# A change to a kernel

A Trainium2 kernel in Tile for eight cores. Each change is traced through the code before it is run; then its result is given, and at the end why.

## The inputs

From the reference program:

~~~python
D_MODEL = 2048
BATCH = 1
SEQ = 256
DEPTH = 1
PLE_DIM = 256
R_HEADS = 16
R_HEAD = 64
R_WIDTH = R_HEADS * R_HEAD
DECAY_LORA = 64
AAA_LORA = 64
GATE_LORA = 160
R_GN_EPS = 64e-5
RWKV_COLS = 3 * R_WIDTH + DECAY_LORA + AAA_LORA + GATE_LORA
M_HEADS = 8
M_QK = 64
M_V = 128
M_WIDTH = M_HEADS * M_V
CONV_K = 4
CHUNK = 128
M_NORM_EPS = 1e-6
MLSTM_COLS = 2 * M_HEADS * M_QK + 2 * M_WIDTH + 2 * M_HEADS
GATE_COLS = 2 * D_MODEL
IN_COLS = RWKV_COLS + MLSTM_COLS + GATE_COLS
N_GROUPS = 4
EXPERTS_PER_GROUP = 8
N_EXPERTS = N_GROUPS * EXPERTS_PER_GROUP
TOP_K = 2
D_EXPERT = 512
MOE_BLOCK = 128
LN_EPS = 1e-5
ALPHA = (2 * DEPTH) ** 0.25
BETA = (8 * DEPTH) ** -0.25
kernel_name = 'hybrid_rwkv7_mlstm_hmoe_block'
F32 = jnp.float32
~~~

The reference program's inputs, by name, type and shape, before any split over the cores:

~~~text
x: bfloat16 [1, 256, 2048]
p: bfloat16 [1, 1, 256, 256]
w_in: bfloat16 [1, 2048, 10544]
mu_shift: bfloat16 [1, 3360]
w0: bfloat16 [1, 1024]
w_w2: bfloat16 [1, 64, 1024]
a0: bfloat16 [1, 1024]
w_a2: bfloat16 [1, 64, 1024]
w_g2: bfloat16 [1, 160, 1024]
k_k: bfloat16 [1, 1024]
k_a: bfloat16 [1, 1024]
r_k: bfloat16 [1, 16, 64]
lnx_w: bfloat16 [1, 1024]
lnx_b: bfloat16 [1, 1024]
conv_w: bfloat16 [1, 4, 1024]
conv_b: bfloat16 [1, 1024]
i_bias: bfloat16 [1, 8]
f_bias: bfloat16 [1, 8]
mh_w: bfloat16 [1, 1024]
b_gate: bfloat16 [1, 4096]
w_br: bfloat16 [1, 1024, 2048]
w_bm: bfloat16 [1, 1024, 2048]
w_out: bfloat16 [1, 2048, 2048]
ln1_w: bfloat16 [1, 2048]
ln1_b: bfloat16 [1, 2048]
w_rg: bfloat16 [1, 2048, 4]
b_rg: bfloat16 [1, 4]
w_re: bfloat16 [1, 2048, 32]
b_re: bfloat16 [1, 32]
w_gate: bfloat16 [1, 32, 2048, 512]
w_up: bfloat16 [1, 32, 2048, 512]
w_down: bfloat16 [1, 32, 512, 2048]
w_pg: bfloat16 [1, 2048, 2048]
w_ple: bfloat16 [1, 256, 2048]
ln2_w: bfloat16 [1, 2048]
ln2_b: bfloat16 [1, 2048]
~~~

## The kernel

This version passes the check below. Parts that the changes do not touch are left out, as marked.

~~~python
import math
import contextlib
import concourse.bass as bass
import concourse.tile as tile
from concourse import mybir
F32 = mybir.dt.float32
BF = mybir.dt.bfloat16
U8 = mybir.dt.uint8
I32 = mybir.dt.int32
ACT = mybir.ActivationFunctionType
ALU = mybir.AluOpType
AX = ("core_a", "core_b", "hbm")
RG = [list(range(8))]
ALPHA = 2.0 ** 0.25
CDEC = 0.5 * math.exp(-0.5)
CAP = 64
NR = 17
def input_shard_spec():
    return {
        "w_w2": (None, None, AX), "w_a2": (None, None, AX), "w_g2": (None, None, AX),
        "w0": (None, AX), "a0": (None, AX), "k_k": (None, AX), "k_a": (None, AX),
        "lnx_w": (None, AX), "lnx_b": (None, AX), "r_k": (None, AX, None),
        "i_bias": (None, AX), "f_bias": (None, AX), "mh_w": (None, AX),
        "w_br": (None, None, AX), "w_bm": (None, None, AX), "w_out": (None, None, AX),
        "w_pg": (None, None, AX), "w_ple": (None, None, AX),
        "w_gate": (None, AX, None, None), "w_up": (None, AX, None, None),
        "w_down": (None, AX, None, None),
    }
def kernel(tc, ins, outs):
    nc = tc.nc
    V, S, G, PE, SY = nc.vector, nc.scalar, nc.gpsimd, nc.tensor, nc.sync
# ... lines 32 to 36 left out
    with es:
        P = es.enter_context(tc.sbuf_pool(name="pers", bufs=1))
        RW = es.enter_context(tc.sbuf_pool(name="ring", bufs=11))
        PS = es.enter_context(tc.psum_pool(name="ps", bufs=4))
        QS = es.enter_context(tc.psum_pool(name="qs", bufs=2))
        GS = es.enter_context(tc.psum_pool(name="gs", bufs=2))
        esA = contextlib.ExitStack()
        W = esA.enter_context(tc.sbuf_pool(name="stage1", bufs=1))
        W2 = esA.enter_context(tc.sbuf_pool(name="stage1r", bufs=2))
        _n = [0]
        def ps(shape, dt=F32, pool=None):
            _n[0] += 1
            if pool is not None:
                return pool.tile(shape, dt, tag="q", name=f"ps{_n[0]}")
            return PS.tile(shape, dt, tag="ps", name=f"ps{_n[0]}")
        def sb(shape, dt, name, pool=P, tag=None):
            if tag:
                return pool.tile(shape, dt, name=name, tag=tag)
            return pool.tile(shape, dt, name=name)
        moe_ring = [None, 0]
        def ring(n=4096):
            _n[0] += 1
            if moe_ring[0] is not None:
                c = moe_ring[1]
                moe_ring[1] += 1
                if c in (10, 11, 22, 23):
                    return moe_ring[0].tile([128, n], BF, tag="w2", name=f"rw{_n[0]}")
            return RW.tile([128, n], BF, tag="w", name=f"rw{_n[0]}")
        def tt(out, a, b, op, eng=V):
            return eng.tensor_tensor(out=out, in0=a, in1=b, op=op)
        def ts(out, a, s1, s2, o0, o1=None, eng=V):
            if o1 is None:
                return eng.tensor_scalar(out=out, in0=a, scalar1=s1, scalar2=None, op0=o0)
            return eng.tensor_scalar(out=out, in0=a, scalar1=s1, scalar2=s2, op0=o0, op1=o1)
        def stt(out, a, s, b, o0, o1):
            return V.scalar_tensor_tensor(out=out, in0=a, scalar=s, in1=b, op0=o0, op1=o1)
        def act(out, in_, func, bias=None, scale=None):
            kw = {}
            if bias is not None:
                kw["bias"] = bias
            if scale is not None:
                kw["scale"] = scale
            return S.activation(out=out, in_=in_, func=func, **kw)
        def mm(out, lhsT, rhs, start, stop):
            PE.matmul(out, lhsT, rhs, start=start, stop=stop)
        nhalf = sb([128, 4], F32, "nhalf")
        V.memset(nhalf[:], -0.5)
        def rsqrt(name, out, x, n, eps, op=ALU.add, pool=None):
            xe = sb([128, n], F32, name + "xe", pool or W)
            ts(xe[:], x, eps, None, op)
            return tt(out, xe[:], nhalf[:, 0:n], ALU.pow, G)
        w_in = ins["w_in"]
        warm = sb([128, 4], F32, "warm")
        act(warm[:], nhalf[:], ACT.Tanh)
        idn = sb([128, 128], BF, "idn")
        G.memset(idn[:], 1.0)
        G.affine_select(out=idn[:], in_=idn[:], pattern=[[-1, 128]], compare_op=ALU.is_equal, fill=0.0, base=0, channel_multiplier=1)
        io_t = sb([128, 256], I32, "io_t", W)
        io_s = sb([128, 128], I32, "io_s", W, tag="t_ios")
# ... lines 96 to 114 left out
        G.dma_start(out=prow2[4:5, :].rearrange("k (a c) -> k a c", a=2), in_=ins["conv_b"][:, :].rearrange("k (a b) -> k a b", a=2)[:, :, ds(pid_g * 64, 64)])
        G.dma_start(out=prow2[5:6, :], in_=ins["r_k"][0].rearrange("h k -> (h k)").unsqueeze(0))
        for q in range(2):
            G.dma_start(out=prow2[6 + 2 * q:8 + 2 * q, :], in_=ins["b_gate"][0, ds(pid_g * 256 + 2048 * q, 256)].rearrange("(j c) -> j c", j=2))
# ... lines 119 to 124 left out
        def rowb(name, src, n):
            t = sb([128, n], BF, name)
            G.dma_start(out=t[:], in_=src.partition_broadcast(128))
            return t
        mhw = rowb("mhw", ins["mh_w"][0, :], 128)
        lnxw = rowb("lnxw", ins["lnx_w"][0, :], 128)
        lnxb = rowb("lnxb", ins["lnx_b"][0, :], 128)
        def wcols(dst, col, n, q=4):
            for j in range(0, 16, q):
                SY.dma_start(out=dst[:, j:j + q, :], in_=w_in[0, j * 128:(j + q) * 128, ds(col, n)].rearrange("(j p) c -> p j c", p=128))
        LW = 288
        wgi = sb([128, 16, 65], BF, "wgi", W)
# ... lines 137 to 161 left out
        for q in range(2):
            r_ = ring()[:].rearrange("p (j c) -> p j c", c=256)
            wg.append(r_)
        for q in (1, 0):
            wcols(wg[q], pid * 256 + 6448 + 2048 * q, 256, 4)
# ... lines 167 to 184 left out
        for jg in range(4):
            for t in range(2):
# ... lines 187 to 189 left out
                (V.tensor_copy if t else S.copy)(out=xT[:, 4 * jg:4 * jg + 4, t * 128:(t + 1) * 128], in_=p[:])
        iot2 = sb([128, 256], F32, "iot")
        iot = iot2[:, 0:128]
        bits = sb([1, 4], F32, "bits")
        for e in range(4):
            V.memset(bits[:, e:e + 1], float(1 << e))
        ios = sb([128, 128], F32, "ios", W, tag="t_io2")
        V.tensor_copy(out=iot2[:], in_=io_t[:])
        V.tensor_copy(out=ios[:], in_=io_s[:])
        idf = sb([128, 128], F32, "idf")
# ... lines 200 to 219 left out
        msk = sb([128, 2, 128], U8, "msk", W)
        stt(msk[:, 0, :], xr[:], 1.0, ltm[:], ALU.is_equal, ALU.mult)
        ts(msk[:, 1, :], kx[:], 1.0, None, ALU.is_equal)
        stp = sb([128, 3, 128], BF, "stp", W)
        for q in range(3):
# ... lines 225 to 228 left out
        MT0 = sb([128, 2, 2, 128], BF, "MT0", W)
        V.tensor_copy(out=MM0[:].rearrange("p c h t -> p (c h) t"), in_=idn[:].unsqueeze(1).to_broadcast([128, 4, 128]))
        V.tensor_copy(out=MT0[:].rearrange("p c h t -> p (c h) t"), in_=idn[:].unsqueeze(1).to_broadcast([128, 4, 128]))
        ET = sb([128, 2, 3, 2, 128], BF, "ET", W)
        T3 = sb([128, 2, 3, 2, 128], BF, "T3", W)
        KR = sb([128, 2, 2, 2, 128], BF, "KR", W)
# ... lines 235 to 237 left out
        def busy(n, after):
            p = ps([128, 512], pool=QS)
            with tc.issue_after(after.ins):
                for _ in range(n):
                    mm(p[:], idn[:], wpl[:].rearrange("p a b -> p (a b)"), True, True)
        def proj(w, c0, n, pool=None, after=None):
            if after is not None:
                with tc.issue_after(after.ins):
                    return proj(w, c0, n, pool)
            p = ps([n, 256], pool=pool)
            for j in range(16):
                wj = w[j // 8][:, j % 8, c0:c0 + n] if isinstance(w, list) else w[:, j, c0:c0 + n]
                last_mm[0] = PE.matmul(p[:], wj, xT[:, j, :], start=j == 0, stop=j == 15)
            return p
        def shift(name, p, mu, om_, n, odt=F32):
            rot = name in ("wa", "g1", "g2")
            zp = sb([n, 257], F32, name + "zp", W2, tag="zp")
            V.memset(zp[:, 0:1], 0.0)
            act(zp[:, 1:257], p, ACT.Copy, scale=mu)
            z = sb([n, 256], odt, name + "z", W2 if rot else W, tag="zt" if rot else None)
            stt(z[:], p, om_, zp[:, 0:256], ALU.mult, ALU.add)
            return z
        def shifti(name, p, i, odt=F32):
            return shift(name, p[:], cols[:, i:i + 1], omu[:, i:i + 1], 128, odt)
        pkp = proj(wkk, 0, 128)
        pcol = ps([128, 9], BF, pool=QS)
# ... lines 264 to 286 left out
        rnt = sb([128, 4], F32, "rnt", W)
        pow_k = rsqrt("rk", rnt[:], pn[:], 4, 1e-24, ALU.max)
        with tc.issue_after(pow_k.ins):
            xc = sb([128, 2, 256], F32, "xc", tag="xc")
# ... lines 291 to 302 left out
        rnx = sb([128, 4, 64], F32, "rnx", W, tag="t_rnx")
        V.tensor_copy(out=rnx[:], in_=rnt[:].unsqueeze(2).to_broadcast([128, 4, 64]))
        Q = sb([128, 257], F32, "Q", W)
        V.memset(Q[:, 0:1], 0.0)
# ... lines 307 to 328 left out
        def c2(a):
            return a.rearrange("p (c t) -> p c t", c=2)
        LT = [sb([128, 2, 128], BF, f"LT{c}", W) for c in range(2)]
        for c in range(2):
# ... lines 333 to 342 left out
            act(LT[c][:], pls[:], ACT.Copy)
            V.copy_predicated(out=MM0[:, c], mask=msk[:, 0, :].unsqueeze(1).to_broadcast([128, 2, 128]), data=pl[:])
            tt(ET[:, c, 0], LT[c][:], stp[:, 0, :].unsqueeze(1).to_broadcast([128, 2, 128]), ALU.mult)
            V.copy_predicated(out=MT0[:, c], mask=msk[:, 1, :].unsqueeze(1).to_broadcast([128, 2, 128]), data=LT[c][:])
            for lv in (1, 2):
                tt(ET[:, c, lv], LT[c][:], stp[:, lv, :].unsqueeze(1).to_broadcast([128, 2, 128]), ALU.mult, G)
        MM = [MM0[:, c] for c in range(2)]
        MT = [MT0[:, c] for c in range(2)]
# ... lines 351 to 420 left out
        BK = sb([128, 2, 128], BF, "BK", W)
# ... lines 422 to 425 left out
        for c in range(2):
            sl = slice(c * 128, (c + 1) * 128)
            for q0, n, lhs, r in ((0, 1, Bn, KR[:, c, 1].rearrange("p b t -> p (b t)")), (1, 2, Kn, KR[:, c].rearrange("p a b t -> p (a b t)"))):
                p = ps([128, n, 2, 128], pool=QS)
                mm(p[:].rearrange("p a b t -> p (a b t)"), lhs[:, sl], r, True, True)
                if c == 0:
                    for a in range(n):
                        tt(T3[:, c, q0 + a], p[:, a], cmask[:, (q0 + a) % 2, :].unsqueeze(1).to_broadcast([128, 2, 128]), ALU.mult)
                else:
                    S.copy(out=T3[:, c, q0:q0 + n], in_=p[:])
# ... lines 436 to 446 left out
        bv = sb([128, 2, 2, 64], F32, "bv", W)
        tt(bv[:], vT[:].rearrange("p t (h c) -> p t h c", h=2), bon[:].unsqueeze(3).to_broadcast([128, 2, 2, 64]), ALU.mult, G)
        bvf = bv[:].rearrange("p t a b -> p t (a b)")
        tt(bvf, bvf, lnxb[:].unsqueeze(1).to_broadcast([128, 2, 128]), ALU.add, G)
        yps = []
        for c in range(2):
# ... lines 453 to 463 left out
            U = sb([128, 2, 64], BF, f"U{c}", W)
# ... lines 465 to 473 left out
            for h in range(2):
# ... lines 475 to 478 left out
                mm(yp[:, h, :], T3[:, c, 0, h, :], U[:, h, :], False, True)
            yps.append(yp)
        ifbf = sb([1, 2], F32, "ifbf", W)
        with tc.issue_after(last_v.ins):
# ... lines 483 to 525 left out
        act(mk_[:], ct[64:128, :], ACT.Copy, scale=0.0625)
        pg = ps([128, 2, 128], pool=QS)
        for t in range(2):
            mm(pg[:, t, :], sg1[:, t * 128:(t + 1) * 128], wgg[:, 0, :], True, False)
            mm(pg[:, t, :], sg2[:, t * 128:(t + 1) * 128], wgg[0:32, 1, :], False, True)
        lwg = sb([128, 2, 128], F32, "lwg", W)
        bvg = sb([128, 2, 128], F32, "bvg", W)
        tt(lwg[:], pg[:], lnxw[:].unsqueeze(1).to_broadcast([128, 2, 128]), ALU.mult)
        tt(bvg[:], pg[:], bvf, ALU.mult)
        yTr = [sb([128, 128], BF, f"yTr{t}") for t in range(2)]
        for t in range(2):
# ... lines 537 to 562 left out
        def bcast(i, every, mine, **kw):
            n = cc.remote_dma_broadcast_einops(every, mine, remote_sem=cc.sems[i], **kw)
            sent = nc.cur_bb.bb.instructions[-1]
            cc.wait_inc(cc.sems[i], n, acquire=[every])
            return sent
        for t in range(2):
            sent_y = bcast(1 + t, yra[t], yTr[t][:], repeat="R p t -> S p R t")
# ... lines 570 to 594 left out
        for s_, t0_, n in ((0, 0, 256), (1, 128, 128)):
            ex = sb([128, n], F32, f"ex{s_}", W, tag="t_av" if s_ == 0 else "t_io3")
            act(ex[:], pM[:, t0_:t0_ + n], ACT.Exp, bias=gcol[:, 0, s_:s_ + 1], scale=-1.0)
            G.affine_select(out=ex[:, 0:128], in_=ex[:, 0:128], pattern=[[1, 128]], compare_op=ALU.is_ge, fill=0.0, base=0, channel_multiplier=-1)
            exs.append(ex)
        ST = sb([128, 3, 128], BF, "ST", W)
        for s_, t0_, n, o in ((0, 0, 256, 0), (1, 128, 128, 2)):
# ... lines 602 to 639 left out
        W = es.enter_context(tc.sbuf_pool(name="stage2", bufs=1, reuse_waits="tile"))
# ... lines 641 to 689 left out
        wrb = sb([128, 16, NR], BF, "wrb", W)
        tt(wrb[:], wrs[:], l1[:, 1, :].unsqueeze(2).to_broadcast([128, 16, NR]), ALU.mult)
        tt(wrs[:], wrs[:], l1[:, 0, :].unsqueeze(2).to_broadcast([128, 16, NR]), ALU.mult)
        prc = ps([128, 2, NR], pool=QS)
        for q, w_ in ((0, wrb), (1, wrs)):
# ... lines 695 to 729 left out
        OH = sb([128, 2, 4, CAP], BF, "OH", W)
        OHw = sb([128, 2, 4, CAP], BF, "OHw", W)
        OHT = sb([128, 2, 256], BF, "OHT", W)
        own = sb([128, 2, 4], F32, "own", W)
# ... lines 734 to 739 left out
        t8 = sb([128, 2, 8], F32, "t8", W)
        rk = sb([128, 2, 4], F32, "rk", W)
        pple = [ps([128, 256], pool=GS) for _ in range(2)]
        def ple(t, a):
            for j in range(16):
                mm(pple[a][:, t * 128:(t + 1) * 128], wpg[:, j, a * 128:(a + 1) * 128], x1T[:, j, t * 128:(t + 1) * 128], j == 0, j == 15)
        prt = ps([128, 2, NR], pool=QS)
        prk = ps([128, 2, 4], pool=QS)
        for t in range(2):
# ... lines 749 to 751 left out
            pow_l = rsqrt(f"l1r{t}", l1r[:, t:t + 1], mv[:, t, 1:2], 1, 1e-5, pool=W)
            for q in range(4):
                p = ps([128, 4, 128], BF)
                for j in range(4):
                    PE.transpose(p[:, j, :], x1a[:, t, 2 * q + j // 2, (j % 2) * 64:(j % 2) * 64 + 64].bitcast(BF), idn[:])
                last_cp = (V.tensor_copy if q % 2 else S.copy)(out=x1T[:, 4 * q:4 * q + 4, t * 128:(t + 1) * 128], in_=p[:])
            for j in range(16):
                last_rt = PE.matmul(prt[:, t, :], x1T[:, j, t * 128:(t + 1) * 128], wrs[:, j, :], start=j == 0, stop=j == 15)
            with tc.issue_after(last_rt.ins):
                ple(0, t)
            with tc.issue_after(last_cp.ins):
                ts(xh[:, t, :].rearrange("p (a b) -> p a b", a=8), x1a[:, t, :, 0:128].bitcast(BF), mv[:, t, 0:1], l1r[:, t:t + 1], ALU.subtract, ALU.mult)
            stt(lg[:, t, :], rcc[:, 1, :], mv[:, t, 0:1], prt[:, t, :], ALU.mult, ALU.add)
            stt(lg[:, t, :], lg[:, t, :], l1r[:, t:t + 1], rcc[:, 0, :], ALU.mult, ALU.add)
            V.tensor_reduce(out=gm[:, t:t + 1], in_=lg[:, t, 0:4], axis=mybir.AxisListType.X, op=ALU.max)
            V.max(out=t8[:, t, :], in_=lg[:, t, 4:12])
            tt(gsel[:, t:t + 1], lg[:, t, 16:17], gm[:, t:t + 1], ALU.is_ge)
            last_mo = stt(mo[:, t, :], lg[:, t, 12:16], t8[:, t, 1:2], gsel[:, t:t + 1].to_broadcast([128, 4]), ALU.is_ge, ALU.mult)
            ts(rk[:, t], mo[:, t], -4096.0, 4096.0, ALU.mult, ALU.add)
        for t in range(2):
            with tc.issue_after(last_rt.ins):
                prk_mm = PE.matmul(prk[:, t, :], gtm[:], mo[:, t, :], start=True, stop=t == 0)
                if t:
                    prk_mm = PE.matmul(prk[:, 1, :], onb[:], mo[:, 0, :], start=False, stop=True)
        for t in range(2):
            with tc.issue_after(last_mo.ins):
                tt(rk[:, t], rk[:, t], prk[:, t], ALU.add)
                tt(OH[:, t], iot2[:, 0:CAP].unsqueeze(1).to_broadcast([128, 4, CAP]), rk[:, t].unsqueeze(2).to_broadcast([128, 4, CAP]), ALU.is_equal)
        with tc.issue_after(prk_mm.ins):
            ple(1, 0)
        lw1 = sb([128, 2, 2, 256], BF, "lw1", W)
        lw2 = sb([128, 2, 2, 256], BF, "lw2", W)
        with tc.issue_after(pow_l.ins):
            for dst, names in ((lw1, ("ln1_w", "ln1_b")), (lw2, ("ln2_w", "ln2_b"))):
                for q, nm in enumerate(names):
                    for g in range(4):
                        G.dma_start(out=dst[32 * g:32 * g + 32, q], in_=ins[nm][0, :].rearrange("(d g c) -> g d c", d=2, g=4)[g].partition_broadcast(32))
        XsT = sb([128, 16, 4 * CAP], BF, "XsT", tag="C")
        for j2 in range(8):
            p = ps([128, 2, 4 * CAP])
            for a in range(2):
                j = 2 * j2 + a
                for t in range(2):
                    last_g = PE.matmul(p[:, a, :], xh[:, t, j * 128:(j + 1) * 128], OH[:, t].rearrange("p a b -> p (a b)"), start=t == 0, stop=t == 1)
            for a in range(2):
                j = 2 * j2 + a
                if j2 % 2:
                    last_xs = ts(XsT[:, j, :], p[:, a, :], l1[:, 0, j:j + 1], l1[:, 1, j:j + 1], ALU.mult, ALU.add)
                else:
                    act(XsT[:, j, :], p[:, a, :], ACT.Identity, bias=l1[:, 1, j:j + 1], scale=l1[:, 0, j:j + 1])
        with tc.issue_after(last_g.ins):
            ple(1, 1)
        sgs = [sb([128, 256], F32, f"sg{a}", W, tag=f"sg{a}") for a in range(2)]
        for a in range(2):
            S.copy(out=sgs[a][:], in_=pple[a][:])
        late = contextlib.ExitStack()
        late.enter_context(tc.issue_after(last_xs.ins))
        pcn = ps([1, 4], pool=QS)
        for t in range(2):
            mm(pcn[:], onb[:, 0:1], mo[:, t, :], t == 0, t == 1)
        cnt = sb([1, 12], F32, "cnt", W)
        flg = sb([1, 1], I32, "flg", W)
        stt(cnt[:, 0:4], pcn[:], CAP + 0.5, bits[:], ALU.is_gt, ALU.mult)
        ts(cnt[:, 4:8], pcn[:], 128.5, 16.0, ALU.is_gt, ALU.mult)
        tt(cnt[:, 0:4], cnt[:, 0:4], cnt[:, 4:8], ALU.add)
        V.tensor_reduce(out=cnt[:, 8:9], in_=cnt[:, 0:4], axis=mybir.AxisListType.X, op=ALU.add)
        V.tensor_copy(out=flg[:], in_=cnt[:, 8:9])
        c4 = sb([128, 2, 8], F32, "c4", W)
        ge = sb([128, 2, 4], F32, "ge", W)
        tt(ge[:], lg[:, :, 0:4], gm[:].unsqueeze(2).to_broadcast([128, 2, 4]), ALU.subtract)
        act(ge[:], ge[:], ACT.Exp)
        el = sb([128, 2, 5], F32, "el", W)
        tt(el[:, :, 0:4], lg[:, :, 12:16], t8[:, :, 0:1].to_broadcast([128, 2, 4]), ALU.subtract)
        tt(el[:, :, 4:5], t8[:, :, 1:2], t8[:, :, 0:1], ALU.subtract)
        act(el[:], el[:], ACT.Exp)
        V.tensor_reduce(out=c4[:, :, 0:1], in_=ge[:], axis=mybir.AxisListType.X, op=ALU.add)
        stt(c4[:, :, 1:2], el[:, :, 4:5], 1.0, c4[:, :, 0:1], ALU.add, ALU.mult)
        ts(c4[:, :, 1:2], c4[:, :, 1:2], 2.0, None, ALU.mult)
        V.reciprocal(out=c4[:, :, 2:3], in_=c4[:, :, 1:2])
        tt(own[:], el[:, :, 0:4], c4[:, :, 2:3].to_broadcast([128, 2, 4]), ALU.mult)
        for t in range(2):
            tt(OHw[:, t], OH[:, t], own[:, t, :].unsqueeze(2).to_broadcast([128, 4, CAP]), ALU.mult)
        late.close()
        def onehots():
            for pr in range(2):
                p = ps([128, 2, 128], BF, pool=QS)
                for t in range(2):
                    PE.transpose(p[:, t, :], OHw[:, t, 2 * pr:2 * pr + 2, :].rearrange("p a b -> p (a b)"), idn[:])
                S.copy(out=OHT[:, pr, :], in_=p[:].rearrange("p a b -> p (a b)"))
        ET_ = mybir.EngineType
        CE = (ET_.PE, ET_.Activation, ET_.DVE)
        def onehot(dst, e, s0, n):
            for t in range(2):
                tt(dst[:, t, :], iot2[:, s0:s0 + n], rk[:, t, e:e + 1].to_broadcast([128, n]), ALU.is_equal)
        H2 = sb([128, 4, 4, 64], BF, "H2o", W)
        ho = sb([128, 2, 256], BF, "ho", W)
        OH2T = sb([128, 4, 256], BF, "OH2T", W)
        povf = sb([128, 2, 8, 256], BF, "povf", W)
        with tc.issue_after(sent_ym):
            G.memset(povf[:].rearrange("p a b c -> p (a b c)"), 0.0)
        def swish(h_, gate, up, w):
            th_ = sb([128, 512], F32, "tho", W, tag="xo")
            act(th_[:, 0:w], gate, ACT.Tanh, scale=0.5)
            stt(th_[:, 0:w], th_[:, 0:w], 1.0, gate, ALU.add, ALU.mult)
            tt(h_, th_[:, 0:w], up, ALU.mult)
        def flip(dst, h_, n):
            p = ps([128, 4, n], BF, pool=QS)
            for f in range(4):
                PE.transpose(p[:, f, :], h_[:, f * 128:(f + 1) * 128], idn[0:n, 0:n])
            S.copy(out=dst, in_=p[:])
        def weighted(oh, e, dst, n):
            for t in range(2):
                tt(oh[:, t, :], oh[:, t, :], own[:, t, e:e + 1].to_broadcast([128, n]), ALU.mult)
            p = ps([128, 256], pool=GS)
            for r0 in range(0, 128, n):
                for t in range(2):
                    mm(p[r0:r0 + n, t * 128:(t + 1) * 128], oh[:, t, :], idn[:], True, True)
            V.tensor_copy(out=dst, in_=p[:])
        def over(e, wts):
            xo = sb([128, 16, 64], BF, f"xo{e}", W, tag="xo")
            for h in range(2):
                p = ps([128, 8, 64], pool=QS)
                for jj in range(8):
                    j = 8 * h + jj
                    for t in range(2):
                        mm(p[:, jj, :], xh[:, t, j * 128:(j + 1) * 128], oh4[:, t, e, :], t == 0, t == 1)
                if h:
                    for jj in range(8):
                        j = 8 + jj
                        act(xo[:, j, :], p[:, jj, :], ACT.Identity, bias=l1[:, 1, j:j + 1], scale=l1[:, 0, j:j + 1])
                else:
                    tt(xo[:, 0:8, :], p[:], l1[:, 0, 0:8].unsqueeze(2).to_broadcast([128, 8, 64]), ALU.mult)
                    tt(xo[:, 0:8, :], xo[:, 0:8, :], l1[:, 1, 0:8].unsqueeze(2).to_broadcast([128, 8, 64]), ALU.add)
            pg = [ps([128, 256], pool=GS) for _ in range(2)]
            for q in range(2):
                for j in range(16):
                    for h in range(2):
                        mm(pg[q][64 * h:64 * h + 64, :], xo[:, j, :], wts[q][j // 8][:, j % 8, 256 * h:256 * h + 256], j == 0, j == 15)
            swish(ho[:, e % 2, :], pg[0][:], pg[1][:], 256)
        def over_down(e, dh, wd):
            if dh == 0:
                p = ps([128, 2, 2, 64], BF, pool=QS)
                for b in range(2):
                    PE.transpose(p[:, b].rearrange("p a s -> p (a s)"), ho[:, e % 2, b * 128:(b + 1) * 128], idn[:])
                S.copy(out=H2[:, e].rearrange("p (a b) s -> p a b s", a=2), in_=p[:].rearrange("p b a s -> p a b s"))
            y2 = sb([128, 512], BF, f"y2{e}{dh}", W, tag=f"y2{dh}")
            py = ps([128, 512], pool=QS)
            for f in range(4):
                for n in range(2):
                    mm(py[64 * n:64 * n + 64, :], H2[:, e, f, :], wd[:, f, n * 512:(n + 1) * 512], f == 0, f == 3)
            V.tensor_copy(out=y2[:, 0:256], in_=py[:, 0:256])
            S.copy(out=y2[:, 256:512], in_=py[:, 256:512])
            for i2 in (0, 2, 1, 3):
                hs = slice(64 * (i2 // 2), 64 * (i2 // 2) + 64)
                p = ps([128, 2, 256], pool=GS if i2 % 2 else QS)
                o = povf[:, dh, 2 * i2:2 * i2 + 2, :]
                for a in range(2):
                    i = 2 * (i2 % 2) + a
                    if i2 % 2:
                        mm(p[:, a, :], idn[:], o[:, a, :], True, False)
                    mm(p[:, a, :], y2[hs, i * 128:(i + 1) * 128], OH2T[hs, e, :], i2 % 2 == 0, True)
                if i2 % 2:
                    S.copy(out=o, in_=p[:])
                else:
                    tt(o, p[:], o, ALU.add)
        flag = nc.values_load(flg[0:1, 0:1], engines=CE, min_val=0, max_val=79)
        most = nc.values_load(flg[0:1, 0:1], engines=CE + (ET_.Pool,), min_val=0, max_val=79)
        pall = sb([128, 2, 8, 8, 32], BF, "pall", tag="A")
        fin = sb([128, 8, 2, 256], BF, "fin", tag="B")
        plea = sb([128, 8, 2, 32], BF, "plea")
        blk2 = contextlib.ExitStack()
        cc = blk2.enter_context(tc.collective(replica_groups=RG, sems=5, shared_outs=[pall[:], fin[:], plea[:]]))
        H = [sb([128, 4, CAP], BF, f"H{e}", W) for e in range(4)]
        oh4 = sb([128, 2, 4, 64], BF, "oh4", W)
        def over_onehots():
            ohw4 = sb([128, 2, 4, 64], BF, "ohw4", W, tag="own2")
            for t in range(2):
                with tc.issue_after(last_xs.ins):
                    tt(oh4[:, t], iot2[:, 64:128].unsqueeze(1).to_broadcast([128, 4, 64]), rk[:, t].unsqueeze(2).to_broadcast([128, 4, 64]), ALU.is_equal)
                tt(ohw4[:, t], oh4[:, t], own[:, t, :].unsqueeze(2).to_broadcast([128, 4, 64]), ALU.mult)
            for e in range(4):
                p = ps([128, 256], pool=GS)
                for r0 in (0, 64):
                    for t in range(2):
                        with tc.issue_after(last_gu[0].ins):
                            mm(p[r0:r0 + 64, t * 128:(t + 1) * 128], ohw4[:, t, e, :], idn[:], True, True)
                S.copy(out=OH2T[:, e, :], in_=p[:])
        def load_gu(e, nm):
            res = []
            for h in range(2):
                r_ = ring()[:].rearrange("p (j c) -> p j c", c=512)
                for j in range(8):
                    SY.dma_start(out=r_[:, j, :], in_=ins[nm][0, e, (8 * h + j) * 128:(8 * h + j + 1) * 128, :])
                res.append(r_)
            return res
        def swiglu(dst, pg, name, n):
            th_ = sb([128, 4, n], F32, name, W, tag=name)
            act(th_[:], pg[:, 0], ACT.Tanh, scale=0.5)
            stt(th_[:], th_[:], 1.0, pg[:, 0], ALU.add, ALU.mult)
            tt(dst, th_[:], pg[:, 1], ALU.mult)
        last_gu = [None]
        def gate_up(e):
            wts = [load_gu(e, "w_gate"), load_gu(e, "w_up")]
            def run(dst, x, name):
                pg = ps([128, 2, 4, CAP])
                for q in range(2):
                    for f in range(4):
                        for j in range(16):
                            last_gu[0] = PE.matmul(pg[:, q, f, :], wts[q][j // 8][:, j % 8, f * 128:(f + 1) * 128], x(j), start=j == 0, stop=j == 15)
                swiglu(dst, pg, name, CAP)
            run(H[e][:], lambda j: XsT[:, j, e * CAP:(e + 1) * CAP], "sth")
            if e == 0:
                with tc.issue_after(last_gu[0].ins):
                    onehots()
                over_onehots()
            with tc.issue_after(last_gu[0].ins), tc.If((flag & (1 << e)) > 0):
                over(e, wts)
        Y = sb([128, 2, 2048], BF, "Y", W, tag="x1T")
        def load_down(e, dh):
            r_ = ring()[:].rearrange("p (f c) -> p f c", c=1024)
            for n in range(2):
                for f in range(4):
                    SY.dma_start(out=r_[:, f, n * 512:(n + 1) * 512], in_=ins["w_down"][0, e, f * 128:(f + 1) * 128, dh * 1024 + n * 512:dh * 1024 + (n + 1) * 512])
            return r_
        def loads(pr, dh):
            return [load_down(2 * pr + i, dh) for i in range(2)]
        def down(pr, dh, wd):
            for n in range(2):
                py = ps([128, 512])
                for f in range(4):
                    for i in range(2):
                        mm(py[64 * i:64 * i + 64, :], H[2 * pr + i][:, f, :], wd[i][:, f, n * 512:(n + 1) * 512], f == 0, f == 3)
                (V.tensor_copy if n else S.copy)(out=Y[:, pr, dh * 1024 + n * 512:dh * 1024 + (n + 1) * 512], in_=py[:])
        def down_over(pr, dhs, wds):
            with tc.If((flag & (3 << 2 * pr)) > 0):
                for i in range(2):
                    with tc.If((flag & (1 << 2 * pr + i)) > 0):
                        for dh in dhs:
                            over_down(2 * pr + i, dh, wds[dh][i])
        def rest():
            n = 128
            xo = [sb([128, 8, n], BF, f"xo3{h}", W, tag=f"u{h + 1}") for h in range(2)]
            w3 = sb([128, 4, 512], BF, "w3", tag="gt")[:]
            for e in range(4):
                oh = sb([128, 2, n], BF, f"oh3{e}", W, tag="mixT0")
                onehot(oh, e, 128, n)
                for j0 in range(0, 16, 4):
                    p = ps([128, 4, n], pool=QS)
                    for jj in range(4):
                        j = j0 + jj
                        for t in range(2):
                            mm(p[:, jj, :], xh[:, t, j * 128:(j + 1) * 128], oh[:, t, :], t == 0, t == 1)
                    for jj in range(4):
                        j = j0 + jj
                        act(xo[j // 8][:, j % 8, :], p[:, jj, :], ACT.Identity, bias=l1[:, 1, j:j + 1], scale=l1[:, 0, j:j + 1])
                pg = [ps([128, 512], pool=QS) for _ in range(2)]
                for q, nm in enumerate(("w_gate", "w_up")):
                    for j0 in range(0, 16, 4):
                        G.dma_start(out=w3, in_=ins[nm][0, e, j0 * 128:(j0 + 4) * 128, :].rearrange("(j p) c -> p j c", p=128))
                        for j in range(4):
                            mm(pg[q][:], xo[(j0 + j) // 8][:, (j0 + j) % 8, :], w3[:, j, :], j0 + j == 0, j0 + j == 15)
                h_ = sb([128, 512], BF, f"h3{e}", W, tag="y20")
                swish(h_[:], pg[0][:], pg[1][:], 512)
                H3 = sb([128, 4, n], BF, f"H3{e}", W, tag="y21")
                flip(H3[:], h_, n)
                OH3T = sb([128, 256], BF, f"OH3T{e}", W, tag="mixT1")
                weighted(oh, e, OH3T[:], n)
                for dh in range(2):
                    for q in range(2):
                        G.dma_start(out=w3, in_=ins["w_down"][0, e, :, dh * 1024 + q * 512:dh * 1024 + (q + 1) * 512].rearrange("(f p) c -> p f c", p=128))
                        py = ps([128, 512], pool=QS)
                        for f in range(4):
                            mm(py[:], H3[:, f, :], w3[:, f, :], f == 0, f == 3)
                        y3 = sb([128, 512], BF, f"y3{e}{dh}{q}", W, tag="oh3y")
                        S.copy(out=y3[:], in_=py[:])
                        for i2 in range(2):
                            p = ps([128, 2, 256], pool=QS)
                            for a in range(2):
                                i = 2 * i2 + a
                                mm(p[:, a, :], y3[:, i * 128:(i + 1) * 128], OH3T[:], True, True)
                            o = povf[:, dh, 4 * q + 2 * i2:4 * q + 2 * i2 + 2, :]
                            tt(o, p[:], o, ALU.add)
        gate_up(0)
        gate_up(1)
        plem = sb([128, 8, 2, 32], BF, "plem", W)
        mrx = sb([128, 2, 2, 128], F32, "mrx", W, tag="u1")
        mrb = sb([128, 2, 256], F32, "mrb", W, tag="u2")
        p = ps([128, 2, 256], pool=QS)
        for t in range(2):
            with tc.issue_after(last_xs.ins):
                V.tensor_copy(out=mrx[:, 0, t, :], in_=mv[:, t, 0:1].to_broadcast([128, 128]))
                V.tensor_copy(out=mrx[:, 1, t, :], in_=l1r[:, t:t + 1].to_broadcast([128, 128]))
        for q in range(2):
            for t in range(2):
                mm(p[:, q, t * 128:(t + 1) * 128], mrx[:, q, t, :], idf[:], True, True)
        S.copy(out=mrb[:], in_=p[:])
        for a in range(2):
            sg = sgs[a]
            stt(sg[:], mrb[:, 0, :], pgb[:, a, 0:1], sg[:], ALU.mult, ALU.add)
            tt(sg[:], sg[:], mrb[:, 1, :], ALU.mult)
            act(sg[:], sg[:], ACT.Tanh, bias=pgb[:, a, 1:2], scale=0.5)
            stt(plem[:, :, a, :], sg[:].rearrange("p (s t) -> p s t", s=8), 1.0, pls2[:, a].rearrange("p (s t) -> p s t", s=8), ALU.add, ALU.mult)
        bcast(0, plea[:], plem[:], rearrange="R p S a t -> S p R a t")
        own2 = sb([128, 2, 256], BF, "own2", W, tag="own2")
        with tc.issue_after(last_xs.ins):
            V.memset(own2[:], 0.0)
        for t in range(2):
            V.tensor_copy(out=own2[:, t, t * 128:(t + 1) * 128], in_=idn[:])
        sel = sb([128, 2, 32], BF, "sel", W)
        V.tensor_copy(out=sel[:], in_=own2[:, :, ds(pid_v * 32, 32)])
        base = sb([128, 512], F32, "base", tag="xc")
        p = ps([128, 512], pool=QS)
        for dh in range(2):
            for g in range(4):
                c = (dh * 4 + g) * 256
                for t in range(2):
                    mm(p[32 * g:32 * g + 32, dh * 256:dh * 256 + 256], sel[:, t, :], xh[:, t, c:c + 256], t == 0, t == 1)
        stt(base[:], p[:], ALPHA, lw1[:, 0].rearrange("p a b -> p (a b)"), ALU.mult, ALU.mult)
        stt(base[:], lw1[:, 1].rearrange("p a b -> p (a b)"), ALPHA, base[:], ALU.mult, ALU.add)
        wd = [loads(0, dh) for dh in range(2)]
        for dh in range(2):
            down(0, dh, wd[dh])
        down_over(0, (0, 1), wd)
        gate_up(2)
        gate_up(3)
        with tc.If(most > 15):
            rest()
        part = sb([128, 2, 8, 8, 32], BF, "part", W, tag="xh")
        pT = [ps([128, 256], pool=QS) for _ in range(2)]
        acc = sb([128, 512], F32, "acc", W)
        st2 = sb([128, 2, 6], F32, "st2", W)
        wd = [loads(1, dh) for dh in range(2)]
        for dh in range(2):
            down(1, dh, wd[dh])
            down_over(1, (dh,), wd)
            for i2 in range(4):
                pc_ = ps([128, 2, 256])
                for a in range(2):
                    i = 8 * dh + 2 * i2 + a
                    mm(pc_[:, a, :], idn[:], povf[:, dh, 2 * i2 + a, :], True, False)
                    for pr in range(2):
                        last_c = PE.matmul(pc_[:, a, :], Y[:, pr, i * 128:(i + 1) * 128], OHT[:, pr, :], start=False, stop=pr == 1)
                o = part[:, dh, :, 2 * i2:2 * i2 + 2, :]
                (V.tensor_copy if i2 % 2 else S.copy)(out=o, in_=pc_[:].rearrange("p a (s t) -> p s a t", s=8))
            bcast(1 + dh, pall[:, dh], part[:, dh], rearrange="R p S a t -> S p R a t")
        for dh in range(2):
            for a in range(2):
                for r in range(9):
                    with tc.issue_after(last_c.ins):
                        for g in range(4):
                            i = 2 * g + a
                            if r == 0:
                                src = plea[:, 4 * dh + g, a, :]
                            else:
                                src = pall[:, dh, r - 1, i, :]
                            mm(pT[dh][32 * g:32 * g + 32, a * 128:a * 128 + 128], src, idn[:], r == 0, r == 8)
            sl = slice(dh * 256, dh * 256 + 256)
            tt(acc[:, sl], pT[dh][:], base[:, sl], ALU.add)
            V.bn_stats(out=st2[:, dh, :], in_=acc[:, sl])
        mg = sb([128, 4], F32, "mg", W)
        V.bn_aggr(out=mg[:, 0:2], in_=st2[:].rearrange("p a b -> p (a b)"))
        stt(mg[:, 1:2], mg[:, 0:1], mg[:, 0:1], mg[:, 1:2], ALU.mult, ALU.add)
        grp = sb([128, 4, 32], F32, "grp")
        for g in range(4):
            for q in range(4):
                V.tensor_scalar(out=grp[32 * g:32 * g + 32, q, :], in0=idf[32 * g:32 * g + 32, 32 * g:32 * g + 32], scalar1=0.25, scalar2=None, op0=ALU.mult)
        p = ps([128, 2], pool=QS)
        mm(p[:], grp[:].rearrange("p a b -> p (a b)"), mg[:, 0:2], True, True)
        ms = sb([128, 4], F32, "ms", W)
        V.tensor_copy(out=ms[:, 0:2], in_=p[:])
        stt(ms[:, 2:3], ms[:, 0:1], ms[:, 0:1], ms[:, 1:2], ALU.mult, ALU.subtract)
        ts(ms[:, 2:3], ms[:, 2:3], -1.0, 0.0, ALU.mult, ALU.max)
        rsqrt("l2r", ms[:, 3:4], ms[:, 2:3], 1, 1e-5, pool=W)
        o1 = sb([128, 512], BF, "o1", W, tag="sg0")
        o2 = sb([128, 2, 256], BF, "o2", W, tag="sg1")
        for dh in range(2):
            sl = slice(dh * 256, dh * 256 + 256)
            stt(o1[:, sl], acc[:, sl], ms[:, 0:1], lw2[:, 0, dh, :], ALU.subtract, ALU.mult)
        for dh in range(2):
            sl = slice(dh * 256, dh * 256 + 256)
            stt(o2[:, dh, :], o1[:, sl], ms[:, 3:4], lw2[:, 1, dh, :], ALU.mult, ALU.add)
            bcast(3 + dh, fin[:, :, dh, :], o2[:, dh, :], repeat="R p f -> S p R f")
            for g in range(4):
                SY.dma_start(out=outs[0][0, :, dh * 1024 + g * 256:dh * 1024 + (g + 1) * 256].rearrange("(r t) c -> t r c", r=8), in_=fin[32 * g:32 * g + 32, :, dh, :])
        blk2.close()
        if len(outs) > 1:
            dbg = outs[1]
            SY.dma_start(out=dbg[0:128, 0:128], in_=yTr[0][:])
            SY.dma_start(out=dbg[0:128, 128:256], in_=yTr[1][:])
            SY.dma_start(out=dbg[0:128, 256:512], in_=yTm[:])
            for t in range(2):
                for j in range(2):
                    SY.dma_start(out=dbg[128:256, j * 256 + t * 128:j * 256 + t * 128 + 128], in_=mixT[t][:, j, :])
            SY.dma_start(out=dbg[256:384, 0:4096], in_=x1T[:].rearrange("p a t -> p (a t)"))
            SY.dma_start(out=dbg[384:512, 0:4096], in_=pall[:].rearrange("p a b c d -> p (a b c d)"))
~~~

## The check

Each version is built for the chip and then run in the instruction-level simulator with its race detector on. The run must end, and the outputs must be finite and agree with the reference within bounds. A version can fail by a data race, a semaphore race, a deadlock, NaN or inf, wrong values, a read of memory that it has not written, or a refusal by the build. The simulator fills memory that was never written with NaN and refuses most reads of bytes that still belong to an earlier tile. Tile gives a tile its slot at its first write; tiles of one tag take their slots in the order in which the code first writes them, while other ready work may be reordered; a deadlock over slots is found when the kernel is built.

## Change 1, to the kernel above

~~~diff
--- before.py
+++ after.py
@@ -914,8 +914,6 @@
                     S.copy(out=o, in_=p[:])
                 else:
                     tt(o, p[:], o, ALU.add)
-        flag = nc.values_load(flg[0:1, 0:1], engines=CE, min_val=0, max_val=79)
-        most = nc.values_load(flg[0:1, 0:1], engines=CE + (ET_.Pool,), min_val=0, max_val=79)
         pall = sb([128, 2, 8, 8, 32], BF, "pall", tag="A")
         fin = sb([128, 8, 2, 256], BF, "fin", tag="B")
         plea = sb([128, 8, 2, 32], BF, "plea")
@@ -948,24 +946,29 @@
             th_ = sb([128, 4, n], F32, name, W, tag=name)
             act(th_[:], pg[:, 0], ACT.Tanh, scale=0.5)
             stt(th_[:], th_[:], 1.0, pg[:, 0], ALU.add, ALU.mult)
-            tt(dst, th_[:], pg[:, 1], ALU.mult)
+            return tt(dst, th_[:], pg[:, 1], ALU.mult)
         last_gu = [None]
+        last_sw = [last_xs]
+        regs = []
         def gate_up(e):
             wts = [load_gu(e, "w_gate"), load_gu(e, "w_up")]
             def run(dst, x, name):
                 pg = ps([128, 2, 4, CAP])
-                for q in range(2):
-                    for f in range(4):
-                        for j in range(16):
-                            last_gu[0] = PE.matmul(pg[:, q, f, :], wts[q][j // 8][:, j % 8, f * 128:(f + 1) * 128], x(j), start=j == 0, stop=j == 15)
-                swiglu(dst, pg, name, CAP)
+                with tc.issue_after(last_sw[0].ins):
+                    for q in range(2):
+                        for f in range(4):
+                            for j in range(16):
+                                last_gu[0] = PE.matmul(pg[:, q, f, :], wts[q][j // 8][:, j % 8, f * 128:(f + 1) * 128], x(j), start=j == 0, stop=j == 15)
+                last_sw[0] = swiglu(dst, pg, name, CAP)
             run(H[e][:], lambda j: XsT[:, j, e * CAP:(e + 1) * CAP], "sth")
             if e == 0:
                 with tc.issue_after(last_gu[0].ins):
-                    onehots()
-                over_onehots()
-            with tc.issue_after(last_gu[0].ins), tc.If((flag & (1 << e)) > 0):
+                    regs.append(nc.values_load(flg[0:1, 0:1], engines=CE, min_val=0, max_val=79))
+            with tc.issue_after(last_sw[0].ins), tc.If((regs[0] & (1 << e)) > 0):
                 over(e, wts)
+            if e == 0:
+                with tc.issue_after(last_gu[0].ins):
+                    regs.append(nc.values_load(flg[0:1, 0:1], engines=CE + (ET_.Pool,), min_val=0, max_val=79))
         Y = sb([128, 2, 2048], BF, "Y", W, tag="x1T")
         def load_down(e, dh):
             r_ = ring()[:].rearrange("p (f c) -> p f c", c=1024)
@@ -983,9 +986,9 @@
                         mm(py[64 * i:64 * i + 64, :], H[2 * pr + i][:, f, :], wd[i][:, f, n * 512:(n + 1) * 512], f == 0, f == 3)
                 (V.tensor_copy if n else S.copy)(out=Y[:, pr, dh * 1024 + n * 512:dh * 1024 + (n + 1) * 512], in_=py[:])
         def down_over(pr, dhs, wds):
-            with tc.If((flag & (3 << 2 * pr)) > 0):
+            with tc.If((regs[0] & (3 << 2 * pr)) > 0):
                 for i in range(2):
-                    with tc.If((flag & (1 << 2 * pr + i)) > 0):
+                    with tc.If((regs[0] & (1 << 2 * pr + i)) > 0):
                         for dh in dhs:
                             over_down(2 * pr + i, dh, wds[dh][i])
         def rest():
@@ -1033,6 +1036,9 @@
                             tt(o, p[:], o, ALU.add)
         gate_up(0)
         gate_up(1)
+        with tc.issue_after(last_sw[0].ins):
+            onehots()
+            over_onehots()
         plem = sb([128, 8, 2, 32], BF, "plem", W)
         mrx = sb([128, 2, 2, 128], F32, "mrx", W, tag="u1")
         mrb = sb([128, 2, 256], F32, "mrb", W, tag="u2")
@@ -1073,9 +1079,9 @@
             down(0, dh, wd[dh])
         down_over(0, (0, 1), wd)
         gate_up(2)
+        with tc.If(regs[1] > 15):
+            rest()
         gate_up(3)
-        with tc.If(most > 15):
-            rest()
         part = sb([128, 2, 8, 8, 32], BF, "part", W, tag="xh")
         pT = [ps([128, 256], pool=QS) for _ in range(2)]
         acc = sb([128, 512], F32, "acc", W)
~~~

### Trace

1. The diff, hunk by hunk.
 - The loads of `flag` and `most` from `flg` before `tc.collective` go away.
 - `swiglu` now returns its last `tt`. The lists `last_sw` and `regs` are new.
 - In `gate_up`, the 2 x 4 x 16 matmuls into `pg` (tag `ps`) get `issue_after(last_sw[0].ins)`. At `e == 0` the calls `onehots()` and `over_onehots()` go away and the first `values_load` takes their place. The `If` around `over` tests `regs[0]`. After it, at `e == 0`, `regs[1]` is loaded with Pool added.
 - `down_over` tests `regs[0]`.
 - `onehots()` and `over_onehots()` move behind `gate_up(1)`. They touch `OHT`, `oh4`, `ohw4` (tag `own2`), `OH2T`, and PSUM tags `q` of QS and GS.
 - `rest()` moves ahead of `gate_up(3)` and tests `regs[1]`.

2. `last_sw` and `last_gu`. `last_sw = [last_xs]`; at j2 = 7 (odd) `last_xs = ts(...)`, so it is an instruction of the Vector engine with an `.ins`. After each trip `last_sw[0]` is the `tt` that `swiglu` returns, again on Vector, since `tt` defaults to `eng=V`. `last_gu[0]` is a PE matmul by the time the first `issue_after(last_gu[0].ins)` runs, because `run` precedes it. No name is used as None.

3. Does holding the gate/up matmuls behind a Vector instruction make a cycle? `issue_after` adds an edge only from instructions that the block traces on the engine of its argument. The block traces matmuls on PE and its argument is on Vector, so it adds no edge to them. Even if it did, `last_xs` and the earlier swiglu wait on nothing later than themselves. No cycle comes from here.

4. The register reads. `regs[0]` is appended at `e == 0` before `regs[0] & (1 << e)` is evaluated in the same call; `regs[1]` is appended before the Python reaches `tc.If(regs[1] > 15)` after `gate_up(2)`. `flg` is written by `V.tensor_copy(out=flg[:], in_=cnt[:, 8:9])` in the `late` block, well before. Engines PE, Activation and DVE cover what `over` and `over_down` issue; `rest` also issues `G.dma_start`, and `regs[1]` includes Pool. Both indices exist when used.

5. The moved producers: who writes each buffer before its first read?
 - `OHT` is written in `onehots()` and first read by `last_c = PE.matmul(..., OHT[:, pr, :], ...)` near the end. The move leaves it earlier than that read.
 - `OH2T` is written in `over_onehots()` and read in `over_down` by `OH2T[hs, e, :]`. The first `over_down` is in `down_over(0, (0, 1), wd)`, after both gate_ups and the new call site. That order holds.
 - `oh4` is written only by `tt(oh4[:, t], iot2[:, 64:128]..., rk[:, t]..., ALU.is_equal)` in `over_onehots()`. Its reader is in `over`: `mm(p[:, jj, :], xh[:, t, j * 128:(j + 1) * 128], oh4[:, t, e, :], t == 0, t == 1)`.

6. Does `over` run before the new call of `over_onehots()`? Trace the order of the code.
 - `gate_up(0)`: `run`, then `values_load`, then `tc.If((regs[0] & 1) > 0): over(0, wts)`. This reads `oh4[:, 0, 0, :]` and `oh4[:, 1, 0, :]`.
 - `gate_up(1)`: `tc.If((regs[0] & 2) > 0): over(1, wts)` reads `oh4[:, t, 1, :]`.
 - Only now `over_onehots()` writes `oh4[:, 0]` and `oh4[:, 1]`, all four e at once.
 - `gate_up(2)` and `gate_up(3)` read it after the write.
 In the old code the call stood inside `gate_up(0)` ahead of the `If`, so all four were served. Now two of the four readers precede the only write.

7. Could a dependency or reordering rescue it? Tile derives dependencies from the access history in trace order. A read traced first makes the later write a write-after-read, so the write is ordered behind the read rather than ahead of it. The `If` blocks are also scheduled as units. Is there an earlier tile under the name? `oh4 = sb([128, 2, 4, 64], BF, "oh4", W)` is a tile with its own default tag, never written before. A tile gets its slot at its first write, so at the read in `over(0)` it has no bytes of its own at all: 2 x 4 x 64 x 2 = 1024 bytes per partition are read with no writer.

8. Does it depend on the data? `flag` has bit e set when an expert's count exceeds `CAP + 0.5` = 64.5. The mean is 256 x 2 / 32 = 16 per expert, so both bits may well be 0 in a run and the body may be skipped. But the instruction is traced and scheduled whatever the flag holds, and the tile needs an address for its operand. If the body does run, the moving operand holds never-written NaN or another tile's bytes. The builder's handling is not printed, so the wording of the failure is open, while the missing writer is not.

9. Remaining places. Tag `own2`: `ohw4` is first written in `over_onehots()`, then `own2` after it; the old order is kept. Tags `u1` and `u2`: `mrx` and `mrb` come before `rest`'s `xo` as before. Tag `xo`: `rest`'s `tho` now falls between the uses of `over(2)` and `over(3)`, in code order with each finished inside its block. Tags `y20` and `y21` lie between `down_over(0)` and `down_over(1)` as before.

10. Does `rest()` before `gate_up(3)` alter a value? It adds into `povf`, which `over_down(0..1)` has already added into and `over_down(2..3)` adds into later, as before. It reads `xh` before tag `xh` passes to `part`. It takes no `ring()` slot, so the ring order of 11 is untouched. Its QS tiles are consumed in order inside the block. This move holds.

11. Weighing. The register moves, the tag order and the `rest` move stand. The one fault is `oh4`: read in `over(0)` and `over(1)` ahead of its only write. It is present on every schedule because trace order fixes it. The forecast is a read of memory never written, most likely met as soon as that read must be given an address; a pass would need the builder to tolerate it and both flag bits to be zero.

Verdict before the run: it reads memory that it has not written, or goes out of bounds (chance of passing: 6 in 100).

### Result

The version read memory that it had not written, or went out of bounds.

~~~text
concourse.bass_interp.WorkerFailure: Worker process crashed during simulation: 5 (exit code 1)
Worker 5 raised RuntimeError: Attempt to read data for sbuf tensor oh4_1728 (id: 242) accessed memory that's potentially conflicting with
- bvg_910 (line 55, id: 149)
~~~

## Trying a fix

Step 6 found this. The refused read of `oh4_1728` (id 242) is the unwritten tile; `bvg_910` (id 149) is the stage-1 tile `bvg`, last owner of the bytes. Only the `oh4` writes must precede `gate_up(0)`; the calls behind `gate_up(1)` can stay, since `OH2T` and `OHT` are read later.

~~~diff
--- before.py
+++ after.py
@@ -922,9 +922,10 @@
         H = [sb([128, 4, CAP], BF, f"H{e}", W) for e in range(4)]
         oh4 = sb([128, 2, 4, 64], BF, "oh4", W)
+        for t in range(2):
+            with tc.issue_after(last_xs.ins):
+                tt(oh4[:, t], iot2[:, 64:128].unsqueeze(1).to_broadcast([128, 4, 64]), rk[:, t].unsqueeze(2).to_broadcast([128, 4, 64]), ALU.is_equal)
         def over_onehots():
             ohw4 = sb([128, 2, 4, 64], BF, "ohw4", W, tag="own2")
             for t in range(2):
-                with tc.issue_after(last_xs.ins):
-                    tt(oh4[:, t], iot2[:, 64:128].unsqueeze(1).to_broadcast([128, 4, 64]), rk[:, t].unsqueeze(2).to_broadcast([128, 4, 64]), ALU.is_equal)
                 tt(ohw4[:, t], oh4[:, t], own[:, t, :].unsqueeze(2).to_broadcast([128, 4, 64]), ALU.mult)
             for e in range(4):
~~~

Both halves of `oh4` are written on Vector from finished `iot2` and `rk` before any `over` is traced, so all four readers, and `ohw4`, wait for them. No tile is added, and the order within tag `own2` stays. The remaining risk is a fault that the early stop hid, in the moved `rest()` or in the second register load. The tags there look sound, so a pass is likely. Chance of passing: 85 in 100.

The patched version passed the check.

The run confirms that with the two `oh4` writes ahead of `gate_up(0)` the check passes; the patched version was not run on a chip. The patch cures the fault and adds no order beyond it. It gives up only the late place of those two writes. "last owner of the bytes" is more than the message says: it calls the access "potentially conflicting" with `bvg_910`. "Only the `oh4` writes must precede `gate_up(0)`" is stricter than needed: they must be traced before the first `If` around `over`, which stands inside `gate_up(0)`, where the kernel before the change had them. The moved `rest()` and the register loads were not tested alone.

## Why change 1 failed

The rule that decides it comes from the check's description: a tile gets its slot at its first write, and most reads of bytes that still belong to an earlier tile are refused. Before the change `over_onehots()` ran inside `gate_up(0)`, ahead of the `If`. A chip would be harmed too, by the code alone: a taken branch would gather tokens with leftover bytes instead of a one-hot matrix (not run).

The trace in hindsight. The forecast was right, and by the real cause: step 6 decided it by listing the four readers against the single write. One expectation failed. Step 11 says the fault is "most likely met as soon as that read must be given an address"; the build accepted the kernel, and a worker raised the error during simulation. Step 8 had left the builder's handling open, and the result settles that. It also bears on step 8's choice between never-written NaN and another tile's bytes: the message names another tile as potentially in conflict. Step 7's write-after-read ordering was inferred; the message neither shows nor contradicts it. Its count is false: 1024 bytes per partition is the whole tile, while `over(0)` reads only `oh4[:, t, 0, :]` for two values of `t`, which is 2 x 64 x 2 = 256 bytes, and `over(1)` another 256. The patched version's pass agrees with step 5: the writers of `OHT` and `OH2T` could stay behind `gate_up(1)`.

To carry over. When a helper that fills several buffers is moved later, list the readers of each buffer separately, conditional blocks included: here `OHT` and `OH2T` could wait, while `oh4` was read inside the first two `If` blocks.
